# A change to a kernel

A Trainium2 kernel in Tile for eight cores. Each change is traced through the code before it is run; then its result is given, and at the end why.

## The inputs

From the reference program:

~~~python
D_MODEL = 1024
BATCH = 1
SEQ = 1024
DEPTH = 1
RET_HEADS = 4
RET_HD = 64
GDN_HEADS = 4
GDN_HD = 128
HG_HEADS = 4
HG_HD = 64
RET_W = RET_HEADS * RET_HD
GDN_W = GDN_HEADS * GDN_HD
HG_W = HG_HEADS * HG_HD
MIX_W = RET_W + GDN_W + HG_W
CHUNK = 64
CONV_W = 4
ROPE_BASE = 10000.0
N_GROUPS = 4
EXP_PER_GROUP = 8
N_EXPERTS = N_GROUPS * EXP_PER_GROUP
TOP_K = 2
D_EXPERT = 512
MOE_BLOCK = 256
EPS = 1e-6
_SPLITS = (RET_W,) * 4 + (GDN_W,) * 3 + (GDN_HEADS, GDN_HEADS, GDN_W) + (HG_W,) * 4
IN_W = sum(_SPLITS)
_SPLIT_IDX = tuple(int(v) for v in np.cumsum(_SPLITS)[:-1])
kernel_name = 'hybrid_ret_gdn_hgrn2_hmoe'
_drawn_inputs = setup_float32
def setup_float32(seed: int = 0) -> dict:
    key = jax.random.key(0)
    ks = jax.random.split(key, 20)
    f32 = jnp.float32
    def nrm(k, shape, scale):
        return jax.random.normal(k, shape, f32) * scale
    return {
        'x': nrm(ks[0], (BATCH, SEQ, D_MODEL), 1.0),
        'w_in': nrm(ks[1], (DEPTH, D_MODEL, IN_W), D_MODEL ** -0.5),
        'w_out': nrm(ks[2], (DEPTH, MIX_W, D_MODEL), MIX_W ** -0.5),
        'gdn_conv': nrm(ks[3], (DEPTH, CONV_W, 3 * GDN_W), CONV_W ** -0.5),
        'gdn_a_log': jnp.log(jax.random.uniform(ks[4], (DEPTH, GDN_HEADS), f32, 1.0, 16.0)),
        'gdn_dt_bias': nrm(ks[5], (DEPTH, GDN_HEADS), 0.5) - 2.0,
        'ret_norm': 1.0 + nrm(ks[6], (DEPTH, RET_W), 0.02),
        'gdn_norm': 1.0 + nrm(ks[7], (DEPTH, GDN_HD), 0.02),
        'hgrn_norm': 1.0 + nrm(ks[8], (DEPTH, HG_W), 0.02),
        'hgrn_lower_bounds': nrm(ks[9], (DEPTH, HG_W), 0.5),
        'attn_norm': 1.0 + nrm(ks[10], (DEPTH, D_MODEL), 0.02),
        'ffn_norm': 1.0 + nrm(ks[11], (DEPTH, D_MODEL), 0.02),
        'router_group': nrm(ks[12], (DEPTH, D_MODEL, N_GROUPS), D_MODEL ** -0.5),
        'router_expert': nrm(ks[13], (DEPTH, D_MODEL, N_EXPERTS), D_MODEL ** -0.5),
        'w_gate': nrm(ks[14], (DEPTH, N_EXPERTS, D_MODEL, D_EXPERT), D_MODEL ** -0.5),
        'w_up': nrm(ks[15], (DEPTH, N_EXPERTS, D_MODEL, D_EXPERT), D_MODEL ** -0.5),
        'w_down': nrm(ks[16], (DEPTH, N_EXPERTS, D_EXPERT, D_MODEL), D_EXPERT ** -0.5),
        'final_norm': 1.0 + nrm(ks[17], (D_MODEL,), 0.02),
    }
def setup_float32(seed=0):
    import zlib
    import numpy as np
    out = dict(_drawn_inputs(seed))
    spreads = {}
    factors = {'ret_norm': 16.064,
     'gdn_norm': 13.272,
     'hgrn_norm': 18.575,
     'final_norm': 8.275,
     'ffn_norm': 4.179}
    for name, (base, spread) in spreads.items():
        noise = np.random.default_rng([zlib.crc32(name.encode()), seed]).standard_normal(out[name].shape)
        drawn = base * np.exp(spread * noise) if base else spread * noise
        out[name] = jnp.asarray(drawn.astype(out[name].dtype))
    for name, factor in factors.items():
        out[name] = (out[name] * factor).astype(out[name].dtype)
    return out
def setup_inputs():
    return {k: jnp.asarray(v).astype(jnp.bfloat16) for k, v in setup_float32(0).items()}
~~~

## The kernel

This version passes the check below. Parts that the changes do not touch are left out, as marked.

~~~python
import math
import numpy as np
# ... lines 3 to 8 stand in the diff
OP = mybir.AluOpType
AX = mybir.AxisListType
G8 = [list(range(8))]
EPS = 1e-6
NB = 4
CW = 1026
def input_shard_spec():
    ex = (None, ("core_a", "core_b", "hbm"), None, None)
    return {"w_gate": ex, "w_up": ex, "w_down": ex}
def _tables():
    s = np.arange(128)
    t = np.arange(128)
    incl = (s[:, None] <= t[None, :]).astype(np.float32)
    lev = []
    for b in (1, 2, 4, 8, 16, 32, 64):
        m = (s[:, None] // (2 * b) == t[None, :] // (2 * b)) & ((s[:, None] // b) % 2 == 0) & ((t[None, :] // b) % 2 == 1)
        lev.append(m.astype(np.float32))
    perm = np.zeros((128, 64), np.float32)
    for i in range(32):
        perm[i + 32, i] = -1.0
        perm[i, i + 32] = 1.0
    reset = np.tile((np.arange(512) % 32 != 0).astype(np.float32), (128, 1))
    same16 = s[:, None] // 16 == t[None, :] // 16
    m0 = (same16 & (s[:, None] <= t[None, :])).astype(np.int32).view(np.float32)
    m1 = ((s[:, None] // 32 == t[None, :] // 32) & ((s[:, None] // 16) % 2 == 0) & ((t[None, :] // 16) % 2 == 1)).astype(np.int32).view(np.float32)
    bm = (s[:, None] // 32 == np.arange(4)[None, :]).astype(np.float32)
    iota = np.tile(np.arange(128, dtype=np.float32), (128, 1))
    off = {}
    def pack(**parts):
# ... lines 38 to 41 left out
        return np.concatenate(list(parts.values()), 1)
    const = pack(incl=incl, mb=np.where(incl > 0, 0.0, -1e30).astype(np.float32), perm=perm, m0=m0, m1=m1, iota=iota)
    constb = pack(bm=bm, lev=np.concatenate(lev, 1), reset=reset).astype(ml_dtypes.bfloat16)
    heads = []
    for h in range(4):
        lg = math.log(1.0 - 2.0 ** (-5.0 - h))
        d = np.where(incl > 0, np.exp(lg * np.maximum(t[None, :] - s[:, None], 0)), 0.0) * 64 ** -0.5
        zc = np.ones((128, 128))
        zc[:, :64] = (np.exp(lg * (127.0 - s)) * 64 ** -0.5)[:, None]
        xi = np.zeros((128, 512))
        xi[:64] = np.exp(lg * ((np.arange(512) % 128) + 1.0))[None]
        gn = np.tile(np.exp(lg * 128 * np.arange(5))[None], (128, 1))
        heads.append(np.concatenate([d, zc, xi, gn], 1))
# ... lines 55 to 57 left out
    for hf in range(2):
# ... lines 59 to 63 left out
        halves.append(a)
    halves = np.stack(halves).astype(np.float32)
    return const, constb, off, heads, halves
def kernel(tc, ins, outs):
    _body(tc, ins, outs, None)
def _body(tc, ins, outs, probe):
    from contextlib import ExitStack
    nc = tc.nc
    v, a, g, pe, sy = nc.vector, nc.scalar, nc.gpsimd, nc.tensor, nc.sync
# ... lines 73 to 79 left out
    NC_, NH, NV = const_np.shape[1], heads_np.shape[2], halves_np.shape[2]
    pid = sy.partition_id()
# ... lines 82 to 90 left out
    P = st.enter_context(tc.sbuf_pool(name="main", bufs=1))
    D = st.enter_context(tc.tile_pool(name="dram", bufs=1, space=bass.MemoryType.DRAM))
    a_small = st.enter_context(tc.sbuf_pool(name="small", bufs=1))
    def cs(t, k, n=None):
        o, w = off[k]
        return t[:, o:o + (n or w)]
    a.preload_act_table_set("natural_log_exp_and_others")
    x = ins["x"]
    w_in = ins["w_in"]
    wo = P.tile([128, 4, 2, 1024], BF, name="wo")
    A = st.enter_context(tc.sbuf_pool(name="arena", bufs=1))
    M1_ctx = ExitStack()
    M1 = M1_ctx.enter_context(tc.sbuf_pool(name="mix1", bufs=1))
    Mx_ctx = ExitStack()
    M = Mx_ctx.enter_context(tc.sbuf_pool(name="mix", bufs=1))
    TM = Mx_ctx.enter_context(tc.sbuf_pool(name="tmp", bufs=3))
    xs = A.tile([128, 4, 1024], BF, name="xs", offset=32800)
    idb = P.tile([128, 3, 128], BF, name="idb")
    sy.dma_start(out=idb[:], in_=idb_d[:, :].rearrange("p (a b) -> p a b", a=3))
    for tt in range(4):
        e, hh = ((sy, half), (a, halfa))[tt % 2]
        e.dma_start(out=xs[:, tt, :], in_=x[0, bass.ds(hh * 512 + tt * 128, 128), :])
    rowa = a_small.tile([8, 128], BF, name="rowa")
    g.dma_start(out=rowa[:], in_=ins["attn_norm"][0, :].rearrange("(k p) -> k p", p=128))
# ... lines 115 to 118 left out
    g.dma_start(out=flag[:], in_=flag_d[bass.ds(halfg, 1), :].to_broadcast([128, 1]))
    g.dma_start(out=xh[:], in_=x[0, bass.ds(halfg * 508, 4), :])
    hp = P.tile([128, 2], BF, name="hp")
    for i in range(3):
        g.dma_start(out=rows[16 + 4 * i:20 + 4 * i, :], in_=ins["gdn_conv"][0, :, bass.ds(i * 512 + hg * 128, 128)])
    g.dma_start(out=rows[8:16, :], in_=ins["ffn_norm"][0, :].rearrange("(k p) -> k p", p=128))
    g.dma_start(out=rows[28:29, :], in_=ins["gdn_norm"][:, :])
    g.dma_start(out=hp[:, 0:1], in_=ins["gdn_a_log"][:, bass.ds(hg, 1)].to_broadcast([128, 1]))
    g.dma_start(out=hp[:, 1:2], in_=ins["gdn_dt_bias"][:, bass.ds(hg, 1)].to_broadcast([128, 1]))
    rrow = a_small.tile([1, 128], BF, name="rrow")
    g.dma_start(out=rrow[:, 0:64], in_=ins["ret_norm"][:, bass.ds(hg * 64, 64)])
    g.dma_start(out=rrow[:, 64:128], in_=ins["hgrn_norm"][:, bass.ds(hg * 64, 64)])
    W = A.tile([128, 8, CW], BF, name="W", offset=0)
    cols = [(1536, 128, 128), (1024, 128, 0), (512, 64, 896), (3592, 64, 960), (2560, 1, 1024), (2564, 1, 1025), (2048, 128, 256),
            (256, 64, 512), (3336, 64, 576), (0, 64, 384), (3080, 64, 448), (2568, 128, 640), (768, 64, 768), (3848, 64, 832)]
    for c0, w, o in cols:
        sy.dma_start(out=W[:, :, o:o + w], in_=w_in[0, :, bass.ds(c0 + h * w, w)].rearrange("(k p) c -> p k c", p=128))
    K = P.tile([128, NC_], F32, name="K")
    sy.dma_start(out=K[:], in_=const_d[:, :])
    Kb = P.tile([128, constb_np.shape[1]], BF, name="Kb")
    sy.dma_start(out=Kb[:], in_=constb_d[:, :])
    KV = P.tile([128, NV], F32, name="KV")
    sy.dma_start(out=KV[0:64, :], in_=halves_d[bass.ds(half * 64, 64), :])
    KH = P.tile([128, NH], F32, name="KH")
    sy.dma_start(out=KH[:], in_=heads_d[bass.ds(h * 128, 128), :])
# ... lines 144 to 150 stand in the diff
    def late_loads():
        sy.dma_start(out=xo[0:64, :], in_=x[0, bass.ds(pid * 64, 64), :])
        sy.dma_start(out=xo[64:128, :], in_=x[0, bass.ds(pid * 64 + 512, 64), :])
        sy.dma_start(out=wr[:, :, 0:4], in_=ins["router_group"][0, :, :].rearrange("(k p) c -> p k c", p=128))
        sy.dma_start(out=wr[:, :, 4:36], in_=ins["router_expert"][0, :, :].rearrange("(k p) c -> p k c", p=128))
# ... lines 156 to 163 stand in the diff
            load_expert(e)
    w3 = {}
    def load_expert(e):
        for t, n, k in zip(w3[e], ("w_gate", "w_up", "w_down"), (8, 8, 4)):
            src = ins[n][0, e].rearrange("(k p) f -> p k f", p=128)
            for i in range(4):
                sl = slice(i * k // 4, (i + 1) * k // 4)
                sy.dma_start(out=t[:, sl], in_=src[:, sl])
    ident = P.tile([128, 128], F32, name="identf")
    v.tensor_copy(ident[:], idb[:, 0, :])
    ident = ident[:]
    incl = cs(K, "incl")
    eps = P.tile([128, 4], F32, name="eps")
    v.memset(eps[:, 0:1], EPS)
    v.memset(eps[:, 1:2], math.log(128 ** -0.5))
    v.memset(eps[:, 2:3], 1.0)
    v.memset(eps[:, 3:4], 0.0)
    eps_c, lnq_c, one_c, zero_c = (eps[:, i:i + 1] for i in range(4))
    onesf = P.tile([128, 128], F32, name="onesf")
    v.memset(onesf[:], 1.0)
    onesr = P.tile([128, 128], F32R, name="onesr")
    v.tensor_copy(onesr[:], onesf[:])
    bones = P.tile([128, 128], F32, name="bones")
    v.memset(bones[:], 0.0)
    v.memset(bones[0:64, 0:64], 1.0)
# ... lines 189 to 192 left out
    PS = PSctx.enter_context(tc.psum_pool(name="ps", bufs=3))
    PO = PSctx.enter_context(tc.psum_pool(name="po", bufs=1))
    def ps(shape=(128, 512), dt=F32, tag="g"):
        return PS.tile(list(shape), dt, name="ps" + tag, tag=tag)
    def ph_(shape=(128, 512), dt=F32):
        return ps(shape, dt, "h")
    def big(name, w=512, dt=F32):
        return M.tile([128, w], dt, name=name)
    def tmp(dt=F32, w=512, tag="t", p=128):
        return TM.tile([p, w], dt, name=tag, tag=tag, bufs={"t": 4, "cv": 3, "s2": 1, "u": 4}.get(tag, 2))
    def show(name, ap):
        if probe is not None:
            probe(nc, name, ap)
    sq = a_small.tile([128, 8], F32, name="sq")
    hi = A.tile([128, 8, 512], BF, name="xhi", offset=16416)
    lo = A.tile([128, 8, 512], BF, name="xlo", offset=24608)
    pr = ps((128, 32), BF)
    pe.transpose(pr[:, 0:8], rowa[:], idb[0:8, 0, 0:8])
    gc = P.tile([128, 32], F32, name="gc")
    v.tensor_copy(gc[:, 0:8], pr[:, 0:8])
    junk = A.tile([128, 1024], BF, name="junk", offset=40992)
    junkd = A.tile([128, 1024], BF, name="junkd", offset=43040)
    for tt in range(4):
        if tt % 2:
            a.activation(junk[:], xs[:, tt, :], ACT.Square, accum_out=sq[:, tt:tt + 1])
        else:
            v.scalar_tensor_tensor(junkd[:], xs[:, tt, :], 1.0, xs[:, tt, :], op0=OP.mult, op1=OP.mult, accum_out=sq[:, tt:tt + 1])
    for k in range(8):
        pt = ps((128, 512), BF, "gh"[k % 2])
        for tt in range(4):
            pe.transpose(pt[:, tt * 128:(tt + 1) * 128], xs[:, tt, k * 128:(k + 1) * 128], idb[:, 0, :])
        a.activation(hi[:, k, :], pt[:], ACT.Copy, scale=gc[:, k:k + 1])
        v.scalar_tensor_tensor(lo[:, k, :], pt[:], gc[:, k:k + 1], hi[:, k, :], op0=OP.mult, op1=OP.subtract)
    prr = ps((128, 32), BF)
    pe.transpose(prr[:, 0:29], rows[:], idb[0:29, 0, 0:29])
    pe.transpose(prr[:, 30:31], rrow[:], idb[0:1, 0, 0:1])
    v.tensor_copy(gc[:, 8:29], prr[:, 8:29])
    v.tensor_copy(gc[:, 30:31], prr[:, 30:31])
    rs = a_small.tile([128, 4], F32, name="rs")
    a.activation(rs[:], sq[:, 0:4], ACT.Ln, scale=1.0 / 1024, bias=eps_c)
    a.activation(rs[:], rs[:], ACT.Exp, scale=-0.5)
    xhf = M1.tile([4, 1024], F32, name="xhf", tag="craw")
    sqh = a_small.tile([4, 2], F32, name="sqh")
    a.activation(junk[0:4, :], xh[:], ACT.Square, accum_out=sqh[:, 0:1])
    a.activation(sqh[:, 1:2], sqh[:, 0:1], ACT.Ln, scale=1.0 / 1024, bias=eps_c[0:4])
    a.activation(sqh[:, 1:2], sqh[:, 1:2], ACT.Exp, scale=-0.5)
    v.tensor_scalar(xhf[:], xh[:], sqh[:, 1:2], flag[0:4, :], op0=OP.mult, op1=OP.mult)
    R = M1.tile([128, 512], F32, name="R")
    dg = tmp()
    pr2 = ps()
    v.tensor_tensor(dg[:].rearrange("p (a b) -> p a b", a=4), ident.unsqueeze(1).to_broadcast([128, 4, 128]), rs[:].unsqueeze(2).to_broadcast([128, 4, 128]), op=OP.mult)
    pe.matmul(pr2[:], onesf[:], dg[:], start=True, stop=True)
    v.tensor_copy(R[:], pr2[:])
    ph = ps((128, 32))
    for k in range(8):
        pe.transpose(ph[:, k * 4:k * 4 + 4], xhf[:, k * 128:(k + 1) * 128], ident[0:4, 0:4])
# ... lines 249 to 251 left out
    gb = gc[:, 0:8].unsqueeze(2).to_broadcast([128, 8, 4])
    v.tensor_tensor(hft[:], ph[:].rearrange("p (a b) -> p a b", b=4), gb, op=OP.mult)
    v.tensor_copy(hhi[:], hft[:])
    v.tensor_tensor(hlo[:], hft[:], hhi[:], op=OP.subtract)
    raw = M1.tile([128, 3, 516], F32, name="raw")
    def fproj(o, tag):
        p = PO.tile([128, 512], F32, name="pj" + tag, tag=tag) if tag[0] == "o" else ps(tag=tag)
# ... lines 259 to 264 left out
    def conv_in(i):
        p = fproj(i * 128, "g")
        v.tensor_tensor(raw[:, i, 3:515], p[:], R[:], op=OP.mult)
        p = ph_((128, 4))
# ... lines 269 to 274 left out
    for tt in range(4):
        p = ph_((128, 130))
# ... lines 277 to 279 left out
        a.activation(vab[:, tt, :], p[:], ACT.Copy, scale=rs[:, tt:tt + 1])
    conv_in(2)
    def silu(dst, src, gain=None, tag="t"):
        e = tmp(tag=tag)
        v.tensor_scalar(e[:], src, -80.0, None, op0=OP.max)
        a.activation(e[:], e[:], ACT.Exp, scale=-1.0)
        a.activation(e[:], e[:], ACT.Ln, bias=one_c)
        a.activation(e[:], e[:], ACT.Exp, scale=-1.0)
        if gain is None:
            v.tensor_tensor(dst, src, e[:], op=OP.mult)
        else:
            v.scalar_tensor_tensor(dst, src, gain, e[:], op0=OP.mult, op1=OP.mult)
    cq = {}
    def conv(i):
        c = tmp(tag="cv")
        a.activation(c[:], raw[:, i, 0:512], ACT.Copy, scale=gc[:, 16 + 4 * i:17 + 4 * i])
        for j in range(1, 4):
            if i < 2:
                v.scalar_tensor_tensor(c[:], raw[:, i, j:j + 512], gc[:, 16 + 4 * i + j:17 + 4 * i + j], c[:], op0=OP.mult, op1=OP.add)
            else:
                w_ = tmp()
                a.activation(w_[:], raw[:, i, j:j + 512], ACT.Copy, scale=gc[:, 16 + 4 * i + j:17 + 4 * i + j])
                g.tensor_tensor(c[:], c[:], w_[:], op=OP.add)
# ... lines 303 to 305 left out
    def l2norm(i, dst):
        s2 = tmp(F32R, tag="s2")
        a.activation(s2[:], cq[i][:], ACT.Square)
        p = ps()
        pe.matmul(p[:], onesr[:], s2[:], start=True, stop=True)
        rr = tmp()
        a.activation(rr[:], p[:], ACT.Ln, bias=eps_c)
        if i == 0:
            a.activation(rr[:], rr[:], ACT.Exp, scale=-0.5, bias=lnq_c)
        else:
            a.activation(rr[:], rr[:], ACT.Exp, scale=-0.5)
        v.tensor_tensor(kq[:, dst, :], cq[i][:], rr[:], op=OP.mult)
# ... lines 318 to 323 left out
    v.tensor_scalar(sp[:, 0, :], vab[:, :, 128], hp[:, 1:2], None, op0=OP.add)
    v.tensor_scalar(sp[:, 1, :], vab[:, :, 129], -1.0, None, op0=OP.mult)
    v.scalar_tensor_tensor(spa, spz, -1.0, spz, op0=OP.mult, op1=OP.max)
    a.activation(spl, spa, ACT.Exp, scale=-1.0)
    a.activation(spl, spl, ACT.Ln, bias=one_c)
    v.scalar_tensor_tensor(spa, spz, 0.0, spl, op0=OP.max, op1=OP.add)
    nea = a_small.tile([128, 1], F32, name="nea")
    a.activation(nea[:], hp[:, 0:1], ACT.Exp)
# ... lines 332 to 334 left out
    a.activation(beta, sp[:, 3, :], ACT.Exp, scale=-1.0)
    pg = ps((128, 8))
    pe.matmul(pg[:, 0:4], incl, gg, start=True, stop=True)
    pe.matmul(pg[:, 4:8], onesf[:], gg, start=True, stop=True)
# ... lines 339 to 341 left out
    v.tensor_tensor(ekd[:], Gc[:, 4:8], Gc[:, 0:4], op=OP.subtract)
    a.activation(ekd[:], ekd[:], ACT.Exp)
    eGl = a_small.tile([128, 8], F32, name="eGl")
    a.activation(eGl[:], Gc[:], ACT.Exp)
# ... lines 346 to 348 left out
    pG, pB = ps(), ps()
    Df = big("GamT")
    idr4 = ident.unsqueeze(1).to_broadcast([128, 4, 128])
    g.tensor_tensor(dgG[:].rearrange("p (a b) -> p a b", a=4), idr4, Gc[:, 0:4].unsqueeze(2).to_broadcast([128, 4, 128]), op=OP.mult)
    g.tensor_tensor(dgB[:].rearrange("p (a b) -> p a b", a=4), idr4, beta.unsqueeze(2).to_broadcast([128, 4, 128]), op=OP.mult)
    pe.matmul(pG[:], onesf[:], dgG[:], start=True, stop=True)
    pe.matmul(pB[:], onesf[:], dgB[:], start=True, stop=True)
    for tt in range(4):
        sl = slice(tt * 128, tt * 128 + 128)
        v.scalar_tensor_tensor(Df[:, sl], pG[:, sl], Gc[:, tt:tt + 1], cs(K, "mb"), op0=OP.subtract, op1=OP.min)
    eGrow = big("eGrow")
    a.activation(eGrow[:], pG[:], ACT.Exp)
    a.activation(Df[:], Df[:], ACT.Exp)
# ... lines 362 to 405 left out
    for hh in range(2):
# ... lines 407 to 416 left out
    for li in range(1, 7):
        for hh in range(2):
# ... lines 419 to 426 left out
            X = th(f"X{hh}")
# ... lines 428 to 454 left out
    for tp in range(2):
# ... lines 456 to 464 left out
        v.tensor_tensor(QtT[:, sl2].rearrange("p (u t) -> p u t", u=2), qd[:, sl2].rearrange("p (u t) -> p u t", u=2),
                        p[:].rearrange("p (u c t) -> p u c t", u=2, c=2)[:, :, 1, :], op=OP.subtract)
    SP = [None]
    fin = M.tile([128, 192], F32, name="fin")
    for n in range(4):
        sl = slice(n * 128, n * 128 + 128)
        last = n == 3
        p = ps((128, 256))
        if n == 0:
            pe.matmul(p[:, 0:128], kdq[:, n, 0, :], uw[:, n, 0, :], start=True, stop=True)
            pe.matmul(p[:, 128:256], PT[:, sl], ident, start=True, stop=True)
# ... lines 476 to 482 left out
        else:
            s_ = M.tile([128, 256], F32, name=f"SP{n}")
            v.tensor_copy(s_[:], p[:])
            SP.append(s_)
    for i in range(2):
        p = fproj(384 + 128 * i, "h")
        v.tensor_tensor(craw[:, i, :], p[:], R[:], op=OP.mult)
    qe = big("qe")
    rot = M1.tile([64, 2, 512], F32, name="rot", tag="zraw")
    sy.dma_start(out=rot[0:32], in_=craw[32:64])
# ... lines 493 to 495 left out
    for i in range(2):
        g.tensor_tensor(qk[0:64, i, :], craw[0:64, i, :], KV[0:64, 0:512], op=OP.mult)
        g.tensor_tensor(t1[0:64, :], rot[:, i, :], KV[0:64, 512:1024], op=OP.mult)
        g.tensor_tensor(qk[0:64, i, :], qk[0:64, i, :], t1[0:64, :], op=OP.add)
    B = slice(64, 128)
# ... lines 501 to 503 left out
    a.activation(t2[B, :], t2[B, :], ACT.Exp, scale=-1.0)
    a.activation(t2[B, :], t2[B, :], ACT.Ln, bias=one_c[B])
    v.scalar_tensor_tensor(t4[B, :], hfv, 0.0, t2[B, :], op0=OP.min, op1=OP.subtract)
    v.tensor_scalar(t4[B, :], t4[B, :], -10.0, None, op0=OP.max)
    v.tensor_tensor_scan(t3[B, :], cs(Kb, "reset")[B, :], t4[B, :], 0.0, op0=OP.mult, op1=OP.add)
    v.scalar_tensor_tensor(t2[B, :], hfv, 0.0, t2[B, :], op0=OP.max, op1=OP.add)
    kg = qk[B, 1, :]
    a.activation(kg, t2[B, :], ACT.Exp, scale=-1.0)
    e = tmp(tag="u")
    v.tensor_scalar(e[B, :], craw[B, 0, :], -80.0, None, op0=OP.max)
    a.activation(e[B, :], e[B, :], ACT.Exp, scale=-1.0)
    a.activation(e[B, :], e[B, :], ACT.Ln, bias=one_c[B])
    a.activation(e[B, :], e[B, :], ACT.Exp, scale=-1.0)
    qg = qk[B, 0, :]
    v.tensor_tensor(qg, craw[B, 0, :], e[B, :], op=OP.mult)
    show("qkr", qk[:].rearrange("p a b -> p (a b)"))
    show("gcum", t3[B, :])
    E = tmp(tag="u")
    g.tensor_copy(E[0:64, :], KH[0:64, 256:768])
    a.activation(E[B, :], t3[B, :], ACT.Exp)
# ... lines 524 to 527 left out
    g.tensor_tensor(d0[B, :].rearrange("p (n c) -> p n c", c=16), g16, g16[:, :, 7:8].to_broadcast([64, 32, 16]), op=OP.subtract)
    g.tensor_tensor(d1[B, :].rearrange("p (n c) -> p n c", c=32), g32, g32[:, :, 15:16].to_broadcast([64, 16, 32]), op=OP.subtract)
    att = big("att")
    g.memset(att[:], 0.0)
    for lv in range(2):
        qab = M.tile([128, 2, 512], F32, name="qab")
        if lv == 0:
            a.activation(qab[B, 0, :], d0[B, :], ACT.Exp)
            a.activation(qab[B, 1, :], d0[B, :], ACT.Exp, scale=-1.0)
        else:
            v.tensor_scalar(qab[B, 0, :], d1[B, :], 0.0, None, op0=OP.min)
            v.tensor_scalar(qab[B, 1, :], d1[B, :], -1.0, 0.0, op0=OP.mult, op1=OP.min)
            a.activation(qab[B, :, :], qab[B, :, :], ACT.Exp)
        (v if lv else g).tensor_tensor(qab[B], qab[B], qk[B], op=OP.mult)
        p = ph_()
        for tt in range(4):
            sl = slice(tt * 128, tt * 128 + 128)
            pe.matmul(p[:, sl], qab[B, 1, sl], qab[B, 0, sl], start=True, stop=True)
        v.copy_predicated(r4(att[:]), m4(cs(K, ("m0", "m1")[lv])).bitcast(I32), r4(p[:]))
# ... lines 547 to 549 left out
    g.tensor_tensor(d2[B, :].rearrange("p (n c) -> p n c", c=32), g32, g32[:, :, 31:32].to_broadcast([64, 16, 32]), op=OP.subtract)
    a.activation(d2[B, :], d2[B, :], ACT.Exp, scale=-1.0)
# ... lines 552 to 555 left out
    a.activation(egl[B, :], gl[B, :], ACT.Exp)
    cumg = a_small.tile([128, 17], F32, name="cumg")
    v.memset(cumg[B, 0:1], 0.0)
    v.tensor_tensor_scan(cumg[B, 1:17], onesf[B, 0:16], gl[B, :], 0.0, op0=OP.mult, op1=OP.add)
    Fm = a_small.tile([128, 16], F32, name="Fm")
    a.activation(Fm[B, :], cumg[B, 0:16], ACT.Exp)
    v.tensor_copy(Fm[0:64, :].rearrange("p (a b) -> p a b", b=4), KH[0:64, 768:772].unsqueeze(2).to_broadcast([64, 4, 4]))
    qx = big("qx")
    g.tensor_tensor(qx[:].rearrange("p (n c) -> p n c", c=32), qe[:].rearrange("p (n c) -> p n c", c=32), Fm[:].unsqueeze(2).to_broadcast([128, 16, 32]), op=OP.mult)
    pkt = ph_()
    for tt in range(4):
        sl = slice(tt * 128, tt * 128 + 128)
        pe.transpose(pkt[:, sl], kst[:, sl], ident)
# ... lines 569 to 571 left out
    for tt in range(4):
        g.tensor_copy(bv[:, tt, 0:64], vab[:, tt, 0:64])
        g.tensor_tensor(bv[:, tt, 64:320].rearrange("p (a b) -> p a b", a=4), vab[:, tt, 64:128].unsqueeze(1).to_broadcast([128, 4, 64]), cs(Kb, "bm").unsqueeze(2).to_broadcast([128, 4, 64]), op=OP.mult)
    pc = ph_()
    for tt in range(4):
        sl = slice(tt * 128, tt * 128 + 128)
# ... lines 578 to 580 left out
    S = M.tile([128, 16, 64], F32, name="S")
    v.memset(S[B, 0, :], 0.0)
    v.memset(S[0:64, 0, :], 0.0)
    for tt in range(4):
        p = ph_((128, 320))
        pe.matmul(p[:], kt[:, tt * 128:(tt + 1) * 128], bv[:, tt, :], start=True, stop=True)
        dst = S[0:64, tt + 1, :] if tt < 3 else fin[0:64, 128:192]
        v.scalar_tensor_tensor(dst, S[0:64, tt, :], KH[0:64, 769:770], p[0:64, 0:64], op0=OP.mult, op1=OP.add)
        for u in range(4):
            n = tt * 4 + u
            dst = S[B, n + 1, :] if n < 15 else fin[B, 128:192]
            v.scalar_tensor_tensor(dst, S[B, n, :], egl[B, n:n + 1], p[B, 64 + u * 64:128 + u * 64], op0=OP.mult, op1=OP.add)
    show("fin", fin[:])
    rec = M1.tile([128, 8, 192], F32, name="rec", tag="raw")
    with tc.collective(replica_groups=G8, shared_outs=[rec[:]], sems=1) as cc:
        (r_,) = cc.sems
        inc = cc.remote_dma_broadcast_einops(rec[:], fin[:], remote_sem=r_, repeat="R p f -> S p R f")
        cc.wait_inc(r_, inc, acquire=[rec[:]])
    zraw = M1.tile([128, 2, 512], F32, name="zraw", tag="zraw")
    for i in range(2):
        p = fproj(640 + 128 * i, ("oT", "oR")[i])
        v.tensor_tensor(zraw[:, i, :], p[:], R[:], op=OP.mult)
    late_loads()
    gz, gr = zraw[:, 0, :], zraw[:, 1, :]
    silu(gz, gz, gc[:, 28:29], tag="u")
    silu(gr, gr, gc[:, 30:31], tag="u")
    oT = PO.tile([128, 512], F32, name="oT", tag="oT")
    pe.matmul(oT[:], zt[:, 0:128], zt[:, 0:512], start=True, stop=False)
    pW = ps()
    Wx = M.tile([128, 512], F32, name="Wx", tag="eGrow")
    for n in range(4):
        sl = slice(n * 128, n * 128 + 128)
# ... lines 613 to 616 left out
    a.activation(Wx[:, 0:128], QtT[:, 0:128], ACT.Copy)
    a.activation(Wx[:, 128:512], pW[:, 128:512], ACT.Copy)
    oR = PO.tile([128, 512], F32, name="oR", tag="oR")
    pe.matmul(oR[:], zt[:, 0:128], zt[:, 0:512], start=True, stop=False)
    for tt in range(4):
        sl = slice(tt * 128, tt * 128 + 128)
        pe.matmul(oR[0:64, sl], vab[:, tt, 0:64], sc[:, sl], start=False, stop=False)
        pe.matmul(oR[0:64, sl], S[0:64, tt, :], qe[0:64, sl], start=False, stop=False)
        pe.matmul(oR[B, sl], vab[:, tt, 64:128], att[:, sl], start=False, stop=False)
        for u in range(4):
            n = tt * 4 + u
            cl = slice(n * 32, n * 32 + 32)
            pe.matmul(oR[B, cl], S[B, n, :], qe[B, cl], start=False, stop=False)
    vp = v.partition_id()
    Sin = M.tile([128, 192], F32, name="Sin")
    v.tensor_scalar(Sin[:], rec[:, bass.ds(vp & 3, 1), :].rearrange("p a b -> p (a b)"), flag[:], None, op0=OP.mult)
# ... lines 633 to 639 left out
    for i, (o, gate, on, hd) in enumerate(((oT, gz, onesr, 128), (oR, gr, bonesr, 64))):
        s2 = tmp(F32R, tag="s2")
        a.activation(s2[:], o[:], ACT.Square)
        p = ps()
        pe.matmul(p[:], on[:], s2[:], start=True, stop=True)
        rr = tmp()
        a.activation(rr[:], p[:], ACT.Ln, scale=1.0 / hd, bias=eps_c)
        a.activation(rr[:], rr[:], ACT.Exp, scale=-0.5)
        m = tmp()
        v.tensor_tensor(m[:], o[:], gate, op=OP.mult)
        v.tensor_tensor(m[:], m[:], rr[:], op=OP.mult)
        show("mixed%d" % i, m[:])
        mv = m[:].rearrange("p (s t) -> p s t", s=8)
        a.activation(snd[:, :, i, 0, :], mv, ACT.Copy)
        v.tensor_tensor(snd[:, :, i, 1, :], mv, snd[:, :, i, 0, :], op=OP.subtract)
    A2 = a_small
    rcv = A2.tile([128, 8, 2, 2, 64], BF, name="rcv")
    with tc.collective(replica_groups=G8, shared_outs=[rcv[:]], sems=1) as cc:
        (r_,) = cc.sems
        inc = cc.remote_dma_broadcast_einops(rcv[:].rearrange("p r a b t -> p r (a b t)"), snd[:].rearrange("p r a b t -> p r (a b t)"), remote_sem=r_, rearrange="R p S f -> S p R f")
        cc.wait_inc(r_, inc, acquire=[rcv[:]])
    Mx_ctx.close()
    M1_ctx.close()
    N_ctx = ExitStack()
    N = N_ctx.enter_context(tc.sbuf_pool(name="moe", bufs=1, reuse_waits="tile"))
# ... lines 665 to 848 stand in the diff
    P2ctx.close()
    N_ctx.close()
    st.close()
~~~

## The check

Each version is built for the chip and then run in the instruction-level simulator with its race detector on. The run must end, and the outputs must be finite and agree with the reference within bounds. A version can fail by a data race, a semaphore race, a deadlock, NaN or inf, wrong values, a read of memory that it has not written, or a refusal by the build. The simulator fills memory that was never written with NaN and refuses most reads of bytes that still belong to an earlier tile. Tile gives a tile its slot at its first write; tiles of one tag take their slots in the order in which the code first writes them, while other ready work may be reordered; a deadlock over slots is found when the kernel is built.

## Change 1, to the kernel above

~~~diff
--- before.py
+++ after.py
@@ -3,6 +3,8 @@
 import ml_dtypes
 import concourse.bass as bass
 from concourse import mybir
+from concourse.libnrt import PhysicalAddress, get_dma_mask_from_physical, logical_to_physical_core_id
+from concourse.kernels.custom_comms.operand import DstId, remote_transfer
 DT = mybir.dt
 F32, F32R, BF, I32 = DT.float32, DT.float32r, DT.bfloat16, DT.int32
 ACT = mybir.ActivationFunctionType
@@ -144,7 +146,7 @@
     wr = P.tile([128, 8, 36], BF, name="wr")
     xo = P.tile([128, 1024], BF, name="xo")
     wod = ins["w_out"]
-    Y = D.tile([1024 + 512, 1024], BF, name="Y")
+    Ys = [D.tile([1024 + 512, 512], BF, name=f"Y{i}") for i in range(2)]
     hall = D.tile([8, 128, 1024], BF, name="hall")
     zt = P.tile([128, 1024], BF, name="zt")
     g.memset(zt[:], 0.0)
@@ -156,8 +158,9 @@
         sy.dma_start(out=wo[:, :, 0, :], in_=wod[0, 256:768, :].rearrange("(h p) n -> p h n", p=128))
         sy.dma_start(out=wo[0:64, :, 1, :], in_=wod[0, 0:256, :].rearrange("(h p) n -> p h n", p=64))
         sy.dma_start(out=wo[64:128, :, 1, :], in_=wod[0, 768:1024, :].rearrange("(h p) n -> p h n", p=64))
-        for j in range(12):
-            sy.dma_start(out=Y[j * 128:(j + 1) * 128, :], in_=zt[:])
+        for y_ in Ys:
+            for j in range(6):
+                sy.dma_start(out=y_[j * 256:(j + 1) * 256, :].rearrange("(b p) f -> p b f", p=128), in_=zt[:].rearrange("p (b f) -> p b f", b=2))
         for e in range(2):
             w3[e] = (A.tile([128, 8, 512], BF, name=f"wg{e}", offset=e * 24576), A.tile([128, 8, 512], BF, name=f"wu{e}", offset=e * 24576 + 8192),
                      A.tile([128, 4, 1024], BF, name=f"wd{e}", offset=e * 24576 + 16384))
@@ -665,184 +668,223 @@
     N2 = N_ctx.enter_context(tc.sbuf_pool(name="moe2", bufs=2, reuse_waits="tile"))
     for e in (2, 3):
         w3[e] = (N.tile([128, 8, 512], BF, name=f"wg{e}"), N.tile([128, 8, 512], BF, name=f"wu{e}"), N.tile([128, 4, 1024], BF, name=f"wd{e}"))
-        load_expert(e)
+    ffb = N.tile([128, 1024], BF, name="ffb")
+    sy.dma_start(out=ffb[:], in_=ins["ffn_norm"][:, :].to_broadcast([128, 1024]))
+    load_expert(2)
+    load_expert(3)
     fnb = N.tile([128, 1024], BF, name="fnb")
     sy.dma_start(out=fnb[:], in_=ins["final_norm"][:].unsqueeze(0).to_broadcast([128, 1024]))
+    gwr = N.tile([128, 8, 36], F32, name="gwr")
+    v.tensor_tensor(gwr[:], wr[:], gc[:, 8:16].unsqueeze(2).to_broadcast([128, 8, 36]), op=OP.mult)
+    h1 = N.tile([128, 1024], F32, name="h1")
+    hr = N.tile([128, 1024], BF, name="hr")
+    h1T = N.tile([128, 8, 128], F32, name="h1T")
+    sm = N.tile([128, 64], F32, name="sm")
+    junk3 = N.tile([128, 1024], BF, name="junk3")
+    Wd = N.tile([128, 40], F32, name="Wd")
+    v.memset(Wd[:], 0.0)
+    Wall = N.tile([128, 8, 40], F32, name="Wall")
     mx = N.tile([128, 4, 2, 2, 128], BF, name="mx")
     for hf_ in range(2):
-        (v.tensor_copy if hf_ else g.tensor_copy)(mx[:, :, :, :, hf_ * 64:hf_ * 64 + 64].rearrange("p h a b t -> p (h a b) t"),
-                                                  rcv[:, hf_ * 4:hf_ * 4 + 4].rearrange("p h a b t -> p (h a b) t"))
-    h1 = N.tile([128, 1024], F32, name="h1")
-    for nh in range(2):
-        p = ps()
-        ns = slice(nh * 512, nh * 512 + 512)
-        for c in range(16):
-            hh, i, q = c // 4, (c // 2) % 2, c % 2
-            pe.matmul(p[:], mx[:, hh, i, q, :], wo[:, hh, i, ns], start=c == 0, stop=c == 15)
-        v.tensor_tensor(h1[:, ns], p[:], xo[:, ns], op=OP.add)
-    show("h1", h1[:])
-    junk3 = N.tile([128, 1024], BF, name="junk3")
-    sm = N.tile([128, 64], F32, name="sm")
-    a.activation(junk3[:], h1[:], ACT.Square, accum_out=sm[:, 0:1])
-    rs2 = sm[:, 1:2]
-    a.activation(rs2, sm[:, 0:1], ACT.Ln, scale=1.0 / 1024, bias=eps_c)
-    a.activation(rs2, rs2, ACT.Exp, scale=-0.5)
-    hn = N.tile([128, 1024], BF, name="hn")
-    a.activation(hn[:], h1[:], ACT.Copy, scale=rs2)
-    gwr = N.tile([128, 8, 36], F32, name="gwr")
-    v.tensor_tensor(gwr[:], wr[:], gc[:, 8:16].unsqueeze(2).to_broadcast([128, 8, 36]), op=OP.mult)
-    h1T = N.tile([128, 8, 128], F32, name="h1T")
-    for kk in range(2):
-        p = ps()
-        for k in range(4):
-            pe.transpose(p[:, k * 128:(k + 1) * 128], h1[:, (kk * 4 + k) * 128:(kk * 4 + k + 1) * 128], ident)
-        v.tensor_copy(h1T[:, kk * 4:kk * 4 + 4, :].rearrange("p a b -> p (a b)"), p[:])
-    pl = ps((128, 36))
-    for k in range(8):
-        pe.matmul(pl[:], h1T[:, k, :], gwr[:, k, :], start=k == 0, stop=k == 7)
-    lg = N.tile([128, 36], F32, name="lg")
-    v.tensor_scalar(lg[:], pl[:], rs2, None, op0=OP.mult)
-    show("lg", lg[:])
-    ngm = sm[:, 2:3]
-    v.tensor_reduce(ngm, lg[:, 0:4], axis=AX.X, op=OP.max)
-    goh = sm[:, 4:8]
-    v.tensor_scalar(goh, lg[:, 0:4], ngm, None, op0=OP.is_equal)
-    gsc = sm[:, 40:44]
-    v.tensor_tensor_scan(gsc, onesf[:, 0:4], goh, 0.0, op0=OP.mult, op1=OP.add)
-    v.tensor_scalar(gsc, gsc, 1.0, None, op0=OP.is_equal)
-    v.tensor_tensor(goh, goh, gsc, op=OP.mult)
-    ge = sm[:, 8:12]
-    v.tensor_scalar(ge, lg[:, 0:4], ngm, None, op0=OP.subtract)
-    gs = sm[:, 12:13]
-    a.activation(ge, ge, ACT.Exp, accum_out=gs)
-    pgt = sm[:, 13:14]
-    v.reciprocal(pgt, gs)
-    msk = N.tile([128, 32], F32, name="msk")
-    v.tensor_scalar(sm[:, 36:40], goh, 1e30, -1e30, op0=OP.mult, op1=OP.add)
-    v.tensor_tensor(msk[:].rearrange("p (a b) -> p a b", b=8), lg[:, 4:36].rearrange("p (a b) -> p a b", b=8), goh.unsqueeze(2).to_broadcast([128, 4, 8]), op=OP.mult)
-    v.tensor_tensor(msk[:].rearrange("p (a b) -> p a b", b=8), msk[:].rearrange("p (a b) -> p a b", b=8), sm[:, 36:40].unsqueeze(2).to_broadcast([128, 4, 8]), op=OP.add)
-    m8 = sm[:, 16:24]
-    v.max(m8, msk[:])
-    d21 = sm[:, 24:25]
-    v.tensor_tensor(d21, sm[:, 17:18], sm[:, 16:17], op=OP.subtract)
-    a.activation(d21, d21, ACT.Exp)
-    v.tensor_scalar(sm[:, 25:26], d21, 1.0, None, op0=OP.add)
-    v.reciprocal(sm[:, 26:27], sm[:, 25:26])
-    p12 = sm[:, 28:30]
-    v.tensor_tensor(p12[:, 0:1], sm[:, 26:27], pgt, op=OP.mult)
-    v.tensor_tensor(p12[:, 1:2], p12[:, 0:1], d21, op=OP.mult)
-    Wt = N.tile([128, 2, 32], F32, name="Wt")
-    for i in range(2):
-        v.tensor_scalar(Wt[:, i, :], msk[:], sm[:, 16 + i:17 + i], p12[:, i:i + 1], op0=OP.is_equal, op1=OP.mult)
-    Wd = N.tile([128, 32], F32, name="Wd")
-    v.tensor_tensor(Wd[:], Wt[:, 0, :], Wt[:, 1, :], op=OP.add)
-    show("Wd", Wd[:])
-    Wall = N.tile([128, 8, 32], F32, name="Wall")
-    with tc.collective(replica_groups=G8, shared_outs=[Wall[:], hall[:]], sems=1) as cc:
-        (r_,) = cc.sems
-        inc = cc.remote_dma_broadcast_einops(hall[:], hn[:], remote_sem=r_, repeat="R p f -> S R p f")
-        inc += cc.remote_dma_broadcast_einops(Wall[:], Wd[:], remote_sem=r_, repeat="R p f -> S p R f")
-        cc.wait_inc(r_, inc, acquire=[Wall[:], hall[:]])
+        (v.tensor_copy if hf_ else a.copy)(mx[:, :, :, :, hf_ * 64:hf_ * 64 + 64].rearrange("p h a b t -> p (h a b) t"),
+                                           rcv[:, hf_ * 4:hf_ * 4 + 4].rearrange("p h a b t -> p (h a b) t"))
+    with tc.collective(replica_groups=G8, shared_outs=[Wall[:], hall[:]], sems=3) as cc:
+        sems = list(cc.sems)
+        incs = []
+        for nh in range(2):
+            p = ps()
+            ns = slice(nh * 512, nh * 512 + 512)
+            for c in range(16):
+                hh, i, q = c // 4, (c // 2) % 2, c % 2
+                pe.matmul(p[:], mx[:, hh, i, q, :], wo[:, hh, i, ns], start=c == 0, stop=c == 15)
+            v.tensor_tensor(h1[:, ns], p[:], xo[:, ns], op=OP.add)
+            v.tensor_tensor(hr[:, ns], h1[:, ns], ffb[:, ns], op=OP.mult)
+            incs.append(cc.remote_dma_broadcast_einops(hall[:, :, ns], hr[:, ns], remote_sem=sems[nh], repeat="R p f -> S R p f"))
+            a.activation(junk3[:, ns], h1[:, ns], ACT.Square, accum_out=sm[:, nh:nh + 1])
+            p = ph_()
+            for k in range(4):
+                pe.transpose(p[:, k * 128:(k + 1) * 128], h1[:, (nh * 4 + k) * 128:(nh * 4 + k + 1) * 128], ident)
+            a.activation(h1T[:, nh * 4:nh * 4 + 4, :].rearrange("p a b -> p (a b)"), p[:], ACT.Copy)
+        show("h1", h1[:])
+        pl = ps((128, 36))
+        for k in range(8):
+            pe.matmul(pl[:], h1T[:, k, :], gwr[:, k, :], start=k == 0, stop=k == 7)
+        v.tensor_tensor(sm[:, 2:3], sm[:, 0:1], sm[:, 1:2], op=OP.add)
+        rs2 = Wd[:, 32:33]
+        a.activation(sm[:, 2:3], sm[:, 2:3], ACT.Ln, scale=1.0 / 1024, bias=eps_c)
+        a.activation(rs2, sm[:, 2:3], ACT.Exp, scale=-0.5)
+        lg = N.tile([128, 36], F32, name="lg")
+        v.tensor_scalar(lg[:], pl[:], rs2, None, op0=OP.mult)
+        show("lg", lg[:])
+        gmx = sm[:, 3:4]
+        v.tensor_reduce(gmx, lg[:, 0:4], axis=AX.X, op=OP.max)
+        goh = sm[:, 4:8]
+        v.tensor_scalar(goh, lg[:, 0:4], gmx, None, op0=OP.is_equal)
+        gsc = sm[:, 40:44]
+        v.tensor_tensor_scan(gsc, onesf[:, 0:4], goh, 0.0, op0=OP.mult, op1=OP.add)
+        v.scalar_tensor_tensor(goh, gsc, 1.0, goh, op0=OP.is_equal, op1=OP.mult)
+        ge = sm[:, 8:12]
+        v.tensor_scalar(ge, lg[:, 0:4], gmx, None, op0=OP.subtract)
+        gs = sm[:, 12:13]
+        a.activation(ge, ge, ACT.Exp, accum_out=gs)
+        msk = N.tile([128, 32], F32, name="msk")
+        m48 = msk[:].rearrange("p (a b) -> p a b", b=8)
+        v.tensor_scalar(sm[:, 36:40], goh, 1e30, -1e30, op0=OP.mult, op1=OP.add)
+        v.tensor_tensor(m48, lg[:, 4:36].rearrange("p (a b) -> p a b", b=8), goh.unsqueeze(2).to_broadcast([128, 4, 8]), op=OP.mult)
+        v.tensor_tensor(m48, m48, sm[:, 36:40].unsqueeze(2).to_broadcast([128, 4, 8]), op=OP.add)
+        m8 = sm[:, 16:24]
+        v.max(m8, msk[:])
+        d21 = sm[:, 24:25]
+        v.tensor_tensor(d21, sm[:, 17:18], sm[:, 16:17], op=OP.subtract)
+        lastexp = a.activation(d21, d21, ACT.Exp)
+        v.scalar_tensor_tensor(sm[:, 25:26], d21, 1.0, gs, op0=OP.add, op1=OP.mult)
+        p12 = sm[:, 28:30]
+        v.reciprocal(p12[:, 0:1], sm[:, 25:26])
+        v.tensor_tensor(p12[:, 1:2], p12[:, 0:1], d21, op=OP.mult)
+        Wt = N.tile([128, 2, 32], F32, name="Wt")
+        for i in range(2):
+            v.tensor_scalar(Wt[:, i, :], msk[:], sm[:, 16 + i:17 + i], p12[:, i:i + 1], op0=OP.is_equal, op1=OP.mult)
+        v.tensor_tensor(Wd[:, 0:32], Wt[:, 0, :], Wt[:, 1, :], op=OP.add)
+        show("Wd", Wd[:])
+        incs.append(cc.remote_dma_broadcast_einops(Wall[:], Wd[:], remote_sem=sems[2], repeat="R p f -> S p R f"))
+        for nh in range(2):
+            cc.wait_inc(sems[nh], incs[nh], acquire=[hall[:, :, nh * 512:nh * 512 + 512]])
+        cc.wait_inc(sems[2], incs[2], acquire=[Wall[:]])
     PSctx.close()
+    def act_set_after(name, inst):
+        pl_ = a.preload_act_table_set(name)
+        tc.add_manual_dep(pl_.ins, inst.ins.name, mybir.DependencyInfo(mybir.DependencyClass.NoSync, mybir.DependencyReason.DATA), reason="table set order")
+    act_set_after("silu_and_others", lastexp)
     P2ctx = ExitStack()
     Q = P2ctx.enter_context(tc.psum_pool(name="q", bufs=8))
     def q8(shape, dt=F32):
         return Q.tile(list(shape), dt, name="q", tag="q")
+    def fl(ap):
+        return ap.rearrange("p a b -> p (a b)")
     W4 = N.tile([128, 8, 4], F32, name="W4")
     v.tensor_copy(W4[:], Wall[:, :, bass.ds(vp * 4, 4)])
     mk = N.tile([128, 8, 4], BF, name="mk")
     v.tensor_scalar(mk[:], W4[:], 0.0, None, op0=OP.is_gt)
-    cm = N.tile([128, 8, 4], BF, name="cm")
-    v.memset(cm[:, 0, :], 0.0)
-    for j in range(1, 8):
-        v.tensor_tensor(cm[:, j, :], cm[:, j - 1, :], mk[:, j - 1, :], op=OP.add)
-    pp = q8((128, 32))
-    pe.matmul(pp[:], idb[:, 1, :], cm[:].rearrange("p a b -> p (a b)"), start=True, stop=False)
-    pe.matmul(pp[:], idb[:, 2, :], mk[:].rearrange("p a b -> p (a b)"), start=False, stop=True)
+    pp = q8((128, 8, 4))
+    pe.matmul(fl(pp[:]), idb[:, 2, :], fl(mk[:]), start=True, stop=False)
+    for i in range(7):
+        pe.matmul(pp[:, i + 1:8, :], idb[:, 1, :], mk[:, i:i + 1, :].to_broadcast([128, 7 - i, 4]), start=False, stop=i == 6)
     pos = N.tile([128, 8, 4], F32, name="pos")
     pen = N.tile([128, 8, 4], F32, name="pen")
     v.tensor_scalar(pen[:], mk[:], -1e6, 1e6, op0=OP.mult, op1=OP.add)
-    v.tensor_tensor(pos[:].rearrange("p a b -> p (a b)"), pp[:], pen[:].rearrange("p a b -> p (a b)"), op=OP.add)
-    info = N.tile([128, 8, 4, 5], BF, name="info")
-    g.iota(info[:, :, :, 0], [[1, 8], [0, 4]], base=0, channel_multiplier=0, allow_small_or_imprecise_dtypes=True)
+    v.tensor_tensor(pos[:], pp[:], pen[:], op=OP.add)
+    posb = N.tile([128, 8, 4], BF, name="posb")
+    v.tensor_copy(posb[:], pos[:])
+    info = N.tile([128, 8, 4, 7], BF, name="info")
+    g.iota(info[:, :, :, 0], [[128, 8], [0, 4]], base=0, channel_multiplier=0, allow_small_or_imprecise_dtypes=True)
     g.iota(info[:, :, :, 1], [[0, 8], [0, 4]], base=0, channel_multiplier=1, allow_small_or_imprecise_dtypes=True)
-    v.tensor_copy(info[:, :, :, 2], W4[:])
-    v.tensor_tensor(info[:, :, :, 3], W4[:], info[:, :, :, 2], op=OP.subtract)
-    g.memset(info[:, :, :, 4], 1.0)
+    g.memset(info[:, :, :, 6], 1.0)
+    rsw = Wall[:, :, 32:33].to_broadcast([128, 8, 4])
+    g.tensor_copy(info[:, :, :, 2], W4[:])
+    g.tensor_tensor(info[:, :, :, 3], W4[:], info[:, :, :, 2], op=OP.subtract)
+    g.tensor_copy(info[:, :, :, 4], rsw)
+    g.tensor_tensor(info[:, :, :, 5], rsw, info[:, :, :, 4], op=OP.subtract)
     trash = N.tile([128, 4], F32, name="trash")
     g.iota(trash[:], [[128, 4]], base=1024, channel_multiplier=1, allow_small_or_imprecise_dtypes=True)
-    iota = cs(K, "iota")
-    disp = []
-    for e in range(4):
-        pi = q8((128, 5))
+    iob = N.tile([128, 128], BF, name="iob")
+    g.iota(iob[:], [[1, 128]], base=0, channel_multiplier=0, allow_small_or_imprecise_dtypes=True)
+    hrows = hall[:].rearrange("r p f -> (r p) f")
+    def dispatch(e):
+        oh = N2.tile([128, 8, 128], BF, name="oh", tag="oh")
+        v.tensor_tensor(oh[:], iob[:].unsqueeze(1).to_broadcast([128, 8, 128]), posb[:, :, e:e + 1].to_broadcast([128, 8, 128]), op=OP.is_equal)
+        pi = q8((128, 7))
         for j in range(8):
-            oh = N2.tile([128, 128], BF, name="oh", tag="oh", bufs=8)
-            v.tensor_scalar(oh[:], iota, pos[:, j, e:e + 1], None, op0=OP.is_equal)
-            pe.matmul(pi[:], oh[:], info[:, j, e, :], start=j == 0, stop=j == 7)
-        ix = N2.tile([128, 8], F32, name="ix", tag="ix", bufs=4)
+            pe.matmul(pi[:], oh[:, j, :], info[:, j, e, :], start=j == 0, stop=j == 7)
+        ix = N2.tile([128, 12], F32, name="ix", tag="ix", bufs=4)
         ii = N2.tile([128, 2], I32, name="ii", tag="ii", bufs=4)
-        v.tensor_copy(ix[:, 0:5], pi[:])
-        v.scalar_tensor_tensor(ix[:, 5:6], ix[:, 0:1], 128.0, ix[:, 1:2], op0=OP.mult, op1=OP.add)
-        v.tensor_copy(ii[:, 0:1], ix[:, 5:6])
-        v.tensor_tensor(ix[:, 6:7], ix[:, 2:3], ix[:, 3:4], op=OP.add)
-        v.tensor_scalar(ix[:, 4:5], ix[:, 4:5], -1.0, 1.0, op0=OP.mult, op1=OP.add)
-        v.scalar_tensor_tensor(ix[:, 5:6], ix[:, 4:5], trash[:, e:e + 1], ix[:, 5:6], op0=OP.mult, op1=OP.add)
-        v.tensor_copy(ii[:, 1:2], ix[:, 5:6])
+        v.tensor_copy(ix[:, 0:7], pi[:])
+        v.tensor_tensor(ii[:, 0:1], ix[:, 0:1], ix[:, 1:2], op=OP.add)
         xe = N2.tile([128, 1024], BF, name="xe", tag="xe", bufs=4)
-        g.indirect_dma_start(out=xe[:], out_offset=None, in_=hall[:].rearrange("r p f -> (r p) f"),
-                             in_offset=bass.IndirectOffsetOnAxis(ap=ii[:, 0:1], axis=0))
-        disp.append((ix, ii, xe))
-    for e in range(4):
-        ix, ii, xe = disp[e]
-        wge, wue, wde = (t[:] for t in w3[e])
-        xT = N2.tile([128, 8, 128], BF, name="xT", tag="xT")
+        g.indirect_dma_start(out=xe[:], out_offset=None, in_=hrows, in_offset=bass.IndirectOffsetOnAxis(ap=ii[:, 0:1], axis=0))
+        v.tensor_tensor(ix[:, 7:9], ix[:, 2:6:2], ix[:, 3:6:2], op=OP.add)
+        v.tensor_scalar(ix[:, 9:10], ix[:, 6:7], -1.0, 1.0, op0=OP.mult, op1=OP.add)
+        v.tensor_tensor(ix[:, 10:11], ix[:, 0:1], ix[:, 1:2], op=OP.add)
+        v.scalar_tensor_tensor(ii[:, 1:2], ix[:, 9:10], trash[:, e:e + 1], ix[:, 10:11], op0=OP.mult, op1=OP.add)
+        return ix, ii, xe
+    def gathered(d):
+        ix, ii, xe = d
+        xs_ = N2.tile([128, 1024], BF, name="xs_", tag="xs_")
+        a.activation(xs_[:, 0:512], xe[:, 0:512], ACT.Copy, scale=ix[:, 8:9])
+        v.tensor_scalar(xs_[:, 512:1024], xe[:, 512:1024], ix[:, 8:9], None, op0=OP.mult)
+        xT = N2.tile([128, 8, 128], BF, name="xT", tag="xT", bufs=4)
         pt = q8((128, 8, 128), BF)
         for k in range(8):
-            pe.transpose(pt[:, k, :], xe[:, k * 128:(k + 1) * 128], idb[:, 0, :])
-        v.tensor_tensor(xT[:], pt[:], gc[:, 8:16].unsqueeze(2).to_broadcast([128, 8, 128]), op=OP.mult)
+            pe.transpose(pt[:, k, :], xs_[:, k * 128:(k + 1) * 128], idb[:, 0, :])
+        a.activation(xT[:, 0:4], pt[:, 0:4], ACT.Copy)
+        v.tensor_copy(xT[:, 4:8], pt[:, 4:8])
+        return xT
+    def gate_up(e, xT):
+        wge, wue, wde = w3[e]
         pgt_, pup = q8((128, 4, 128)), q8((128, 4, 128))
-        for f in range(4):
-            for k in range(8):
-                pe.matmul(pgt_[:, f, :], wge[:, k, f * 128:(f + 1) * 128], xT[:, k, :], start=k == 0, stop=k == 7)
-            for k in range(8):
-                pe.matmul(pup[:, f, :], wue[:, k, f * 128:(f + 1) * 128], xT[:, k, :], start=k == 0, stop=k == 7)
+        for w_, p in ((wge, pgt_), (wue, pup)):
+            for f in range(4):
+                for k in range(8):
+                    pe.matmul(p[:, f, :], w_[:, k, f * 128:(f + 1) * 128], xT[:, k, :], start=k == 0, stop=k == 7)
         sg = N2.tile([128, 4, 128], BF, name="sg", tag="sg")
         hT = N2.tile([128, 4, 128], BF, name="hT", tag="hT")
-        a.activation(sg[:], pgt_[:], ACT.Silu)
+        i_ = a.activation(sg[:], pgt_[:], ACT.Silu)
         v.tensor_tensor(hT[:], sg[:], pup[:], op=OP.mult)
-        ye = N2.tile([128, 1024], BF, name="ye", tag="ye")
+        return hT, i_
+    def down(e, hT, d):
+        ix, ii, xe = d
+        ye = N2.tile([128, 2, 512], BF, name="ye", tag="ye")
         for nh in range(2):
             pd = q8((128, 512))
             for f in range(4):
-                pe.matmul(pd[:], hT[:, f, :], wde[:, f, nh * 512:(nh + 1) * 512], start=f == 0, stop=f == 3)
+                pe.matmul(pd[:], hT[:, f, :], w3[e][2][:, f, nh * 512:(nh + 1) * 512], start=f == 0, stop=f == 3)
             if nh:
-                a.activation(ye[:, 512:1024], pd[:], ACT.Copy, scale=ix[:, 6:7])
+                a.activation(ye[:, nh, :], pd[:], ACT.Copy, scale=ix[:, 7:8])
             else:
-                v.tensor_scalar(ye[:, 0:512], pd[:], ix[:, 6:7], None, op0=OP.mult)
-        g.indirect_dma_start(out=Y[:], out_offset=bass.IndirectOffsetOnAxis(ap=ii[:, 1:2], axis=0), in_=ye[:], in_offset=None, compute_op=OP.add)
-    ry = N.tile([128, 8, 1024], BF, name="ry", tag="ry")
-    with tc.collective(replica_groups=G8, shared_outs=[ry[:]], sems=1) as cc:
-        (r_,) = cc.sems
-        inc = cc.remote_dma_broadcast_einops(ry[:], Y[0:1024, :].rearrange("(s p) f -> s p f", p=128), remote_sem=r_, rearrange="R S p f -> S p R f")
-        cc.wait_inc(r_, inc, acquire=[ry[:]])
-    for nh in range(2):
-        p = q8((128, 512))
-        ns = slice(nh * 512, nh * 512 + 512)
-        for r in range(8):
-            pe.matmul(p[:], idb[:, 0, :], ry[:, r, ns], start=r == 0, stop=r == 7)
-        v.tensor_tensor(h1[:, ns], h1[:, ns], p[:], op=OP.add)
+                v.tensor_scalar(ye[:, nh, :], pd[:], ix[:, 7:8], None, op0=OP.mult)
+            g.indirect_dma_start(out=Ys[nh][:], out_offset=bass.IndirectOffsetOnAxis(ap=ii[:, 1:2], axis=0), in_=ye[:, nh, :], in_offset=None, compute_op=OP.add)
+    ds_ = [dispatch(e) for e in range(4)]
+    xts = [gathered(d) for d in ds_]
+    hts = {}
+    for e in range(5):
+        if e < 4:
+            hts[e], silu_i = gate_up(e, xts[e])
+        if e:
+            down(e - 1, hts[e - 1], ds_[e - 1])
+    act_set_after("natural_log_exp_and_others", silu_i)
+    ry = A.tile([128, 8, 1024], BF, name="ry", offset=24576)
+    fo = A.tile([128, 8, 1024], BF, name="fo", offset=0)
+    rys = [ry[:, 0:4, :].rearrange("p a (b c) -> p (a b) c", c=512), ry[:, 4:8, :].rearrange("p a (b c) -> p (a b) c", c=512)]
+    with tc.collective(replica_groups=G8, shared_outs=[ry[:]], sems=2) as cc:
+        sems = list(cc.sems)
+        incs = [cc.remote_dma_broadcast_einops(rys[nh], Ys[nh][0:1024, :].rearrange("(s p) f -> s p f", p=128), remote_sem=sems[nh], rearrange="R S p f -> S p R f") for nh in range(2)]
+        v.memset(fo[:], 0.0)
+        for nh in range(2):
+            cc.wait_inc(sems[nh], incs[nh], acquire=[rys[nh]])
+        for nh in range(2):
+            p = q8((128, 512))
+            ns = slice(nh * 512, nh * 512 + 512)
+            for r in range(8):
+                pe.matmul(p[:], idb[:, 0, :], rys[nh][:, r, :], start=r == 0, stop=r == 7)
+            v.tensor_tensor(h1[:, ns], h1[:, ns], p[:], op=OP.add)
+            a.activation(junk3[:, ns], h1[:, ns], ACT.Square, accum_out=sm[:, 30 + nh:31 + nh])
     show("h2", h1[:])
-    a.activation(junk3[:], h1[:], ACT.Square, accum_out=sm[:, 30:31])
-    rs3 = sm[:, 31:32]
-    a.activation(rs3, sm[:, 30:31], ACT.Ln, scale=1.0 / 1024, bias=eps_c)
+    rs3 = sm[:, 32:33]
+    v.tensor_tensor(rs3, sm[:, 30:31], sm[:, 31:32], op=OP.add)
+    a.activation(rs3, rs3, ACT.Ln, scale=1.0 / 1024, bias=eps_c)
     a.activation(rs3, rs3, ACT.Exp, scale=-0.5)
     ob = N.tile([128, 1024], BF, name="ob")
     v.scalar_tensor_tensor(ob[:], h1[:], rs3, fnb[:], op0=OP.mult, op1=OP.mult)
-    fo = N.tile([128, 8, 1024], BF, name="fo", tag="ry")
     with tc.collective(replica_groups=G8, shared_outs=[fo[:]], sems=1) as cc:
         (r_,) = cc.sems
-        inc = cc.remote_dma_broadcast_einops(fo[:], ob[:], remote_sem=r_, repeat="R p f -> S p R f")
-        cc.wait_inc(r_, inc, acquire=[fo[:]])
+        for arm in tc.SwitchCoreId([mybir.EngineType.Pool], n=512):
+            rank = arm.logical % 8
+            ph0 = logical_to_physical_core_id(arm.logical - rank, arm.node_id_4, trn_type="TRN2")
+            free = get_dma_mask_from_physical(arm.pa.phys, ph0)
+            mask = sum(1 << q for q in [q for q in range(16) if free >> q & 1][:8])
+            pa = PhysicalAddress.from_phys(ph0)
+            cc.remote_dma_fused([remote_transfer(dst_ids=[DstId(rid=pa.rid, pnc=pa.pnc)], dma_engine_mask=mask, remote_sem=r_.sem, src=ob[:], dst=fo[:, rank, :])])
+            if rank == 0:
+                cc.wait_inc(r_, 64, acquire=[fo[:]])
     out = outs[0]
     for hf_ in range(2):
         (sy, a)[hf_].dma_start(out=out[0, hf_ * 512:(hf_ + 1) * 512, :].rearrange("(r p) f -> p r f", p=64), in_=fo[hf_ * 64:hf_ * 64 + 64])
~~~

### Trace

1. The hunks in order.
- Imports: `PhysicalAddress`, `remote_transfer` and others.
- `Y` becomes `Ys`, two DRAM tiles of [1536, 512]. The zeroing loop is rewritten.
- `ffb` is loaded by broadcast before experts 2 and 3.
- The router half is moved into a collective with three semaphores. `hall` now carries h1·ffn_norm without the row scale, and `Wd`/`Wall` widen to 40 columns with the scale in column 32.
- Two table preloads carry manual edges.
- Dispatch uses `posb`, `iob` and 7-column `info`. The expert loop is staggered.
- `ry` and `fo` move into arena `A` at offsets 24576 and 0. The last exchange becomes a gather onto rank 0.

2. Zeroing. Each trip of `for j in range(6)` covers rows j·256 to j·256+255. As "(b p) f -> p b f" that is [128,2,512], matching `zt` as "p (b f)". j=0 covers 0–255, j=5 covers 1280–1535. Both `Ys` are written in full before any accumulate reads them.

3. Router half. `hr[:, ns]` = h1·ffb, with `ffb` written by its own load. For nh=0 the sum goes to `sm[:,0:1]`, for nh=1 to `sm[:,1:2]`; they meet in `sm[:,2:3]`, scaled 1/1024. rs2 goes to `Wd[:, 32:33]`. Does the broadcast of `Wd` read unwritten columns 33–39? `v.memset(Wd[:], 0.0)` writes all 40 first. Probabilities: formerly 1/gs · 1/(1+d), now the reciprocal of (d+1)·gs, which is equal. `gsc` equal to 1, times `goh`, is the same first-maximum mask.

4. Semaphores of that collective. `sems[0]`, `sems[1]`, `sems[2]` each carry one broadcast and one wait, with `incs[0..2]` appended in the order half 0, half 1, Wall. No wait can be met by another transfer's increments. All sends are written before the waits, and no send consumes `hall` or `Wall`, so cores do not wait in a circle. The acquires cover columns 0–511, 512–1023 and all of `Wall`.

5. Positions. The first matmul, with `idb[:, 2, :]`, writes all 32 columns with start. For i=0 the block-0 mask is added to blocks 1–7, for i=3 to blocks 4–7, for i=6 to block 7 only. Block j thus receives the masks of blocks 0 to j−1, which is the old `cm`. The group stays in one bank, and later matmuls find the bits set by the first, so they add. The Trainium skill states exactly that rule for a matmul without the first flag.

6. Does bf16 spoil `posb`? Real positions below 128 are exact integers; masked entries are near 1e6 and cannot equal 0–127. `iob` holds 0–127 exactly. `info` column 0 is 128·r, at most 896 = 7·128, exact; column 1 is at most 127. Their sum is formed in fp32 and converted to int32. Columns 2+3 and 4+5 are high and low parts: `ix[:, 2:6:2]` takes 2 and 4, `ix[:, 3:6:2]` takes 3 and 5, so ix 7 is the weight and ix 8 the scale. Empty slots have both at 0. Their scatter row is 1024+p+128e, at most 1535, inside `Ys`.

7. Engine legality. GpSimd ops here touch `W4`, `Wall`, `info`, `trash` and `iob`, all SBUF. `pos` takes one PSUM input. `pi` goes to SBUF by VectorE. `pt` is read by ScalarE and VectorE; one bank, but Tile serializes same-bank pairs of engines.

8. PSUM slots: `q` has 8. First writes run pp, pi0–pi3, pt0–pt3, pgt/pup0, pgt/pup1, pd for expert 0, and so on. The ninth, pt3, takes pp's slot, freed by `pos`. pgt1 needs earlier tiles freed by copies that need no later slot. `hT` has 2 slots: e=2 writes the third, needing `down(0)`, which is written in trip e=1. `xT`, `xe`, `ix`, `ii` have 4 each. `ye` rotates by 2 with its scatters. No cycle appears.

9. Arena. wg1 is 24576–32768 and wu1 32768–40960; `ry` is 16384 bytes, ending at 40960, where wd1 begins. `fo` covers wg0 and wu0, 0–16384. Could a peer write `ry` while wg1 is in use? `shared_outs=[ry[:]]` puts the claim on the tile, whose slot needs the releases of wg1/wu1 after `gate_up(1)`; all those readers are earlier and wait on nothing in the collective. `memset(fo)` needs only `gate_up(0)` finished. The builder's ready mechanism is not printed, but the old `fo` likewise reused `ry`'s slot as a shared output.

10. Space: `N` loses `hn` (2048) and the 16384-byte `ry`/`fo` slot; additions such as `ffb`, `hr`, `xs_` ×2, two more `xT` and larger `oh` come to about 15 KiB. The total shrinks.

11. Reduction. rys[0] views `ry[:,0:4,:]` as [128,8,512], rys[1] the rest, each with its own semaphore and acquire. Scatters of both halves precede the sends and share `Ys[nh]`, so Tile orders them. Repeated accumulates by the four experts are ordered as accesses to one tile.

12. Last gather. Each rank sends `ob` to rank 0's `fo[:, rank, :]` over 8 queues; 8 senders × 8 = 64, agreeing with `wait_inc(r_, 64, ...)` if each queue adds one. Can another core read unwritten `fo`? The memset of all of `fo` closes that. The other ranks write zeros to their `out`; whether the check reads those outputs is not printed. The zero fill suggests that only rank 0 counts. Unit and mask behaviour of `remote_dma_fused` is unseen too.

13. Table preloads. The edge links each preload to `lastexp` or the last Silu. The passing version ran Silu without a preload, and the Trainium skill says the back end puts a load before an activation that needs one. A misplaced preload would cost time only.

14. Weighing. No certain fault was met. The riskiest access is the remote write into `fo[:, rank, :]` on rank 0, closed by `shared_outs=[fo[:]]` after the memset and by the wait for 64. What remains is the unseen handling of the non-zero ranks' outputs and of the fused send. The forecast is a pass.

Verdict before the run: it passes the check (chance of passing: 68 in 100).

### Result

The version passed the check.

## Why change 1 passed

A near version read memory that it had not written, or went out of bounds:

~~~text
concourse.bass_interp.WorkerFailure: Worker process crashed during simulation: 2 (exit code 1), 4 (exit code 1), 5 (exit code 1), 7 (exit code 1)
Worker 2 raised RuntimeError: Attempt to read data for sbuf tensor Wd_1269 (id: 194) accessed memory that's potentially conflicting with
- bv_982 (line 574, id: 156)
(The other workers' errors are in this exception's `raised`, and on stderr.)
~~~

From that version to this one:

~~~diff
--- before.py
+++ after.py
@@ -683,4 +683,5 @@
     junk3 = N.tile([128, 1024], BF, name="junk3")
     Wd = N.tile([128, 40], F32, name="Wd")
+    v.memset(Wd[:], 0.0)
     Wall = N.tile([128, 8, 40], F32, name="Wall")
     mx = N.tile([128, 4, 2, 2, 128], BF, name="mx")
@@ -857,4 +858,5 @@
         sems = list(cc.sems)
         incs = [cc.remote_dma_broadcast_einops(rys[nh], Ys[nh][0:1024, :].rearrange("(s p) f -> s p f", p=128), remote_sem=sems[nh], rearrange="R S p f -> S p R f") for nh in range(2)]
+        v.memset(fo[:], 0.0)
         for nh in range(2):
             cc.wait_inc(sems[nh], incs[nh], acquire=[rys[nh]])
~~~

The place nearest to breaking was the send of `Wd`. The change widens it to `N.tile([128, 40], F32, name="Wd")`, yet the router writes only `Wd[:, 0:32]` and column 32 through `rs2 = Wd[:, 32:33]`. The broadcast `remote_dma_broadcast_einops(Wall[:], Wd[:], ...)` reads all 40 columns, so columns 33 to 39 need a writer. `v.memset(Wd[:], 0.0)` is that writer.

The near version lacks this line, and its message names the pair: a read of `Wd_1269` met bytes that conflict with `bv_982`, an earlier tile. The rule comes from the message and the stated check: most reads of bytes that still belong to an earlier tile are refused, this send's read of `Wd` among them.

The other added line, `v.memset(fo[:], 0.0)`, serves the last exchange. The fused send has one destination, `DstId(rid=pa.rid, pnc=pa.pnc)` for `ph0`, and only `rank == 0` declares the wait, so seven cores receive nothing in `fo`, while every core stores `fo` to `out`. Without that memset those stores would likely read bytes left by wg0 and wu0, which share offsets 0 to 16384; not run separately, since the near run stopped at `Wd`.

On a chip. No chip run of this version is shown, and a pass in the simulator leaves that open.

The trace in hindsight. Step 3 decided it, asking about "unwritten columns 33–39" and closing it with the memset; step 12 closed `fo` likewise.

Step 8's "pt3, takes pp's slot" is unsupported: pp, four pi and pt0 to pt2 fill eight slots, so pt3 is the ninth, but nothing printed shows which freed slot it takes; the count itself stands. 

Step 10's "about 15 KiB" was given without its terms: the additions it names come to 14336 bytes, against 18432 lost, so its conclusion stands. Steps 9 and 12 rested on unprinted builder behaviour: the ready mechanism, the fused send and its count of 64, and whether zero outputs on the other ranks are accepted. The pass settles these for the checker.

To carry over. When a change widens a tile that is sent or stored whole, or narrows a broadcast to one receiver, check that every column on every core has a writer before the whole-tile read.
